# A change to a kernel

A Trainium2 kernel in Tile. Each change is traced through the code before it is run; then its result is given, and at the end why.

## The inputs

From the reference program:

~~~python
D_MODEL = 1024
BATCH = 1
SEQ = 512
DEPTH = 4
CHUNK = 64
N_MIXERS = 3
EPS = 1e-6
POOL_WINDOWS = (2, 4, 8, 16)
N_POOL_GROUPS = len(POOL_WINDOWS)
POOL_GROUP = D_MODEL // N_POOL_GROUPS
SB_HEAD_DIM = 64
SB_HEADS = D_MODEL // SB_HEAD_DIM
Q_BLOCK = 128
S5_GROUP = 16
S5_GROUPS = D_MODEL // S5_GROUP
S5_STATE = 64
S5_DT_MIN = 1e-3
S5_DT_MAX = 1e-1
MEM_LEN = 256
XA_HEADS = 4
XA_HEAD_DIM = D_MODEL // XA_HEADS
D_FF = ((8 * D_MODEL // 3 + 127) // 128) * 128
CONV_WIDTH = 3
N_POOL_LAYERS = (DEPTH + 2) // 3
N_SB_LAYERS = (DEPTH + 1) // 3
N_S5_LAYERS = DEPTH // 3
DEPTH_2 = 2
D_MIX = D_MODEL
N_GROUPS = 4
GROUP_WIDTH = D_MIX // N_GROUPS
HEAD_DIM = 64
GROUP_HEADS = GROUP_WIDTH // HEAD_DIM
MLA_Q_LORA = D_MODEL // 4
MLA_KV_LORA = D_MODEL // 8
MLA_NOPE = HEAD_DIM
MLA_ROPE = HEAD_DIM // 2
MLA_V = HEAD_DIM
ROPE_BASE = 10000.0
DIFF_QK = HEAD_DIM // 2
IDX_HEADS = 8
IDX_DIM = 32
TOPK_MAX = 256
NUM_BUCKETS = 32
MAX_DISTANCE = 128
NORM_EPS = 1e-6
NEG = -1e30
def setup_inputs(seed=0):
    out = dict(first_inputs(seed))
    for name, value in second_inputs(seed + 1).items():
        if name != "x":
            out[name + "_2"] = value
    return out
def setup_inputs(seed=0):
    import zlib
    import numpy as np
    out = dict(_drawn_inputs(seed))
    spreads = {}
    factors = {'s5_a_re': 8.0,
     's5_a_im': 2.996,
     's5_log_dt': 3.078,
     's5_b_re': 3.983,
     's5_b_im': 4.035,
     's5_c_re': 4.004,
     's5_c_im': 4.049,
     'xa_norm_g': 8.0,
     'mem_norm_g': 7.109,
     'ffn_conv_b': 3.369,
     'mla_qa_g_2': 8.0,
     'mla_kva_g_2': 8.0,
     'diff_lambda_2': 4.036,
     'diff_subln_g_2': 3.488}
    for name, (base, spread) in spreads.items():
        noise = np.random.default_rng([zlib.crc32(name.encode()), seed]).standard_normal(out[name].shape)
        drawn = base * np.exp(spread * noise) if base else spread * noise
        out[name] = __import__('jax').numpy.asarray(drawn.astype(out[name].dtype))
    for name, factor in factors.items():
        out[name] = (out[name] * factor).astype(out[name].dtype)
    return out
~~~

## The kernel

This version passes the check below. Parts that the changes do not touch are left out, as marked.

~~~python
import math
from contextlib import ExitStack
import concourse.bass as bass
import concourse.tile as tile
from concourse import mybir
F32 = mybir.dt.float32
F32R = mybir.dt.float32r
BF16 = mybir.dt.bfloat16
I32 = mybir.dt.int32
AF = mybir.ActivationFunctionType
ALU = mybir.AluOpType
PSUM = bass.MemoryType.PSUM
DRAM = bass.MemoryType.DRAM
D, S, MEM, DEPTH, DFF = 1024, 512, 256, 4, 2816
EPS = 1e-6
NEG = -1e30
KB = D // 128
NB = S // 128
FB = DFF // 128
WINDOWS = (2, 4, 8, 16)
VEC = {}
def _vec(name, n):
    VEC[name] = (sum(c for _, c in VEC.values()), n)
for _l in range(DEPTH):
    for _n in ("mixg", "xag", "memg", "ffng"):
        _vec(f"{_n}{_l}", 8)
    for _k in range(3):
        _vec(f"cw{_l}_{_k}", 2 * FB)
    _vec(f"cb{_l}", 2 * FB)
for _j in range(2):
    _vec(f"poolsc{_j}", 8)
# ... lines 32 to 35 left out
    for _k in range(3):
        _vec(f"cv{_j}_{_k}", 2)
_vec("fin", 8)
_vec("fing", 8)
NVEC = sum(c for _, c in VEC.values())
# ... lines 41 to 54 left out
class Ker:
    def __init__(self, ctx, tc, I, out, dbg=None, upto=99):
        self.ctx, self.tc, self.nc, self.I, self.out, self.dbg, self.upto = ctx, tc, tc.nc, I, out, dbg, upto
        nc = self.nc
        P = lambda name, **k: ctx.enter_context(tc.tile_pool(name=name, bufs=1, **k))
        self.cp = P("const")
        self.wp = P("w")
        self.ap_ = P("act")
        self.tp = P("tmp")
        self.psp = P("ps", space=PSUM)
        self.dp = P("dram", space=DRAM)
        self.vec = self.cp.tile([128, NVEC], F32, name="vec")
# ... lines 67 to 75 stand in the diff
        nc.vector.memset(self.ones[:, 2:3], 1.0 / 128)
        nc.vector.memset(self.ones[:, 3:4], 1.0)
    def v(self, name, i):
        o, n = VEC[name]
        assert i < n
        return self.vec[:, o + i:o + i + 1]
    def T(self, shape=(128, 512), dt=F32, bufs=8, tag="t", name="t"):
        return self.tp.tile(list(shape), dt, tag=tag, name=name, bufs=bufs)
    def A(self, shape=(128, 2, 512), dt=F32R, name="a"):
        return self.ap_.tile(list(shape), dt, tag="a", name=name, bufs=18)
    def acc(self, shape=(128, 512), name="acc"):
        return self.psp.tile(list(shape), F32, tag="acc", name=name, bufs=3)
    def pops(self, shape=(128, 512), name="po"):
        return self.psp.tile(list(shape), F32, tag="po", name=name, bufs=1)
    def zps(self, shape=(128, 512), name="z"):
        return self.psp.tile(list(shape), F32, tag="z", name=name, bufs=2)
    def trps(self, shape=(128, 512), name="tr"):
        return self.psp.tile(list(shape), F32, tag="tr", name=name, bufs=2)
    def split(self, hi, lo, src, g=None):
        nc = self.nc
        if g is None:
            nc.scalar.activation(hi, src, AF.Copy)
            nc.vector.tensor_sub(lo, src, hi.bitcast(F32))
        else:
            nc.scalar.activation(hi, src, AF.Copy, scale=g)
            nc.vector.scalar_tensor_tensor(lo, src, g, hi.bitcast(F32), op0=ALU.mult, op1=ALU.subtract)
    def wload(self, ap, n):
        raw = self.wp.tile([128, 1024], F32, tag="wr", name="wr", bufs=2)
        hi = self.wp.tile([128, 1024], F32R, tag="wh", name="wh", bufs=3)
        lo = self.wp.tile([128, 1024], F32R, tag="wl", name="wl", bufs=3)
        self.nc.sync.dma_start(raw[:, :n], ap)
        self.split(hi[:, :n], lo[:, :n], raw[:, :n])
        return hi, lo
    def mm3(self, ps, w, x, first, last):
        t = self.nc.tensor
        t.matmul(ps, w[0], x[0], start=first, stop=False)
        t.matmul(ps, w[0], x[1], start=False, stop=False)
        t.matmul(ps, w[1], x[0], start=False, stop=last)
    def lin(self, ps, wname, m, xs, k0=0):
        W = self.I[wname]
        n = len(xs)
        for p in range(0, n, 8):
            c = min(8, n - p)
            hi, lo = self.wload(W[m][:, (k0 + p) * 128:(k0 + p + c) * 128], c * 128)
            for i in range(c):
                s = slice(i * 128, (i + 1) * 128)
                x = xs[p + i]
                self.mm3(ps, (hi[:, s], lo[:, s]), (x[:, 0, :], x[:, 1, :]), p + i == 0, p + i == n - 1)
    def sumsq(self, blocks):
# ... lines 125 to 127 left out
        for i, b in enumerate(blocks):
# ... lines 129 to 132 left out
            else:
                sq.append(t)
        return sq
    def rsq(self, sq, col, n=S, ncol=1):
        nc = self.nc
        nb = n // 128
        ps = self.trps([128, nb], name="rps")
# ... lines 140 to 148 left out
    def bcast(self, rt, n=S, tag="rb"):
        nc = self.nc
        ps = self.trps([128, n], name="rbps")
        for b in range(n // 128):
            nc.tensor.transpose(ps[:, b * 128:(b + 1) * 128], rt[:, b:b + 1].to_broadcast([128, 128]), self.ident)
        rb = self.T((128, n), tag=tag, name=tag, bufs=2 if tag == "rb" else 1)
        nc.scalar.activation(rb, ps, AF.Copy)
        return rb
    def norm(self, blocks, colname=0):
        sq = self.sumsq(blocks)
        rt = self.rsq(sq, self.ones[:, colname:colname + 1])
        return rt, self.bcast(rt)
    def splits(self, blocks, gname):
        out = []
        for k, b in enumerate(blocks):
            x = self.A(name="xs")
            self.split(x[:, 0, :], x[:, 1, :], b, self.v(gname, k))
            out.append(x)
        return out
    bg = None
    def tick(self, n=1):
        for _ in range(n):
            if self.bg is not None and next(self.bg, 0) == 0:
                self.bg = None
    def dump(self, name, blocks=None):
# ... lines 174 to 218 stand in the diff
            pss = [self.acc([128, 2, 256], name="vps") for _ in range((nb + 1) // 2)]
            for kp in range(2):
                hi, lo = self.wload(self.I[wname][i0 + 2 * q + kp], 1024)
                for k in range(4):
                    kk = kp * 4 + k
                    c = slice(k * 256, (k + 1) * 256)
                    for b in range(nb):
                        t = slice(b * 128, (b + 1) * 128)
                        self.mm3(pss[b // 2][:, b % 2, :], (xs[kk][:, 0, t], xs[kk][:, 1, t]), (hi[:, c], lo[:, c]),
# ... lines 228 to 238 stand in the diff
            if 0 < k < KB - 1:
                nc.gpsimd.tensor_add(sq[0], sq[0], t)
            else:
                sq.append(t)
        rt = self.rsq(sq, self.ones[:, 0:1], n=MEM)
        self.rtm = self.cp.tile([128, 2], F32, name="rtm")
        nc.vector.tensor_copy(self.rtm, rt[:, :2])
        self.rbm = self.bcast(rt, n=MEM, tag="rbm")
    def mem_kv(self, l, kvp):
        nc = self.nc
        K = lambda name, shape: self.T(shape, tag="kvt", name=name, bufs=2)
        ms = []
        for k in range(KB):
            mt = K("mt", (128, MEM))
            nc.sync.dma_start(mt, self.I["mem"][:, k, :])
            if k % 2 == 0:
                x = self.A((128, 2, 2, MEM), name="mx")
            self.split(x[:, k % 2, 0, :], x[:, k % 2, 1, :], mt, self.v(f"memg{l}", k))
            ms.append(x[:, k % 2])
        kt = kvp.tile([128, KB, 2, MEM], F32R, tag="kt", name="kt")
        vt = kvp.tile([128, 2, 2, D], F32R, tag="vt", name="vt")
        def work():
            for mp in range(KB // 2):
                ps = self.acc([128, 2, MEM], name="kps")
                for i in range(2):
                    hi, lo = self.wload(self.I["xa_wk"][l * 8 + 2 * mp + i], 1024)
                    for k in range(KB):
# ... lines 266 to 280 stand in the diff
        _, rb = self.norm(self.h)
        os_ = []
        with self.tc.tile_pool(name=f"xa{l}", bufs=1) as mp:
            def queries(hd):
                qs = []
                for i in range(2):
                    ps = self.acc(name="qps")
                    self.lin(ps, "xa_wq", l * 8 + hd * 2 + i, xs)
                    t = self.T(name="qf")
                    nc.vector.tensor_mul(t, ps, rb)
                    q = self.A(name="q")
                    self.split(q[:, 0, :], q[:, 1, :], t)
                    qs.append(q)
                return qs
            def attend(hd, qs):
                probs = []
                for bp in range(2):
                    z = self.zps([128, 2, MEM], name="xz")
                    for i in range(2):
                        b = 2 * bp + i
                        t = slice(b * 128, (b + 1) * 128)
                        for d in range(2):
                            kk = hd * 2 + d
                            self.mm3(z[:, i, :], (qs[d][:, 0, t], qs[d][:, 1, t]), (kt[:, kk, 0, :], kt[:, kk, 1, :]),
# ... lines 305 to 308 left out
                    p = mp.tile([128, 2, MEM], F32, tag="p", name="p", bufs=4)
# ... lines 310 to 315 left out
                    probs.append(p)
                pts = []
                for mb in range(2):
# ... lines 319 to 322 left out
                    pt = mp.tile([128, 2, S], F32R, tag="pt", name="pt", bufs=2)
                    self.split(pt[:, 0, :], pt[:, 1, :], tr)
                    pts.append(pt)
                for d in range(2):
                    ps = self.pops(name="ops")
                    c = hd * 256 + d * 128
                    for mb in range(2):
                        self.mm3(ps, (vt[:, mb, 0, c:c + 128], vt[:, mb, 1, c:c + 128]),
                                 (pts[mb][:, 0, :], pts[mb][:, 1, :]), mb == 0, mb == 1)
                    o = self.A(name="o")
                    self.split(o[:, 0, :], o[:, 1, :], ps)
                    os_.append(o)
            q = [queries(0), queries(1)]
            attend(0, q[0])
            q.append(queries(2))
            attend(1, q[1])
            q.append(queries(3))
# ... lines 340 to 342 left out
    def project(self, xs, wname, m0, k0=0):
        for m in range(KB):
            ps = self.acc(name="wps")
            self.lin(ps, wname, m0 + m, xs, k0)
            self.nc.vector.tensor_add(self.h[m], ps, self.h[m])
    def ffn(self, l):
        nc = self.nc
        xs = self.splits(self.h, f"ffng{l}")
        _, rb = self.norm(self.h)
        def up(i):
            cs = []
            for part in range(2):
                m = part * FB + i
                ps = self.acc(name="ups")
                self.lin(ps, "ffn_w_up", l * 2 * FB + m, xs)
                u = self.T((128, 2 + S), name="u")
                nc.gpsimd.memset(u[:, 0:2], 0.0)
                nc.vector.tensor_mul(u[:, 2:], ps, rb)
                c = self.T(name="c")
                nc.scalar.activation(c, u[:, 2:], AF.Identity, scale=self.v(f"cw{l}_2", m), bias=self.v(f"cb{l}", m))
                nc.vector.scalar_tensor_tensor(c, u[:, 1:1 + S], self.v(f"cw{l}_1", m), c, op0=ALU.mult, op1=ALU.add)
                nc.vector.scalar_tensor_tensor(c, u[:, 0:S], self.v(f"cw{l}_0", m), c, op0=ALU.mult, op1=ALU.add)
                cs.append(c)
# ... lines 366 to 368 left out
            x = self.A(name="hid")
            self.split(x[:, 0, :], x[:, 1, :], p)
# ... lines 371 to 373 left out
            self.project(hid, "ffn_w_down", l * 8, k0)
        a = [up(i) for i in range(0, 8)]
        b = [up(i) for i in range(8, 12)]
        down(a, 0)
        b += [up(i) for i in range(12, 16)]
        c = [up(i) for i in range(16, 19)]
# ... lines 380 to 386 stand in the diff
        with self.tc.tile_pool(name="sb", bufs=1) as mp:
            one = self.ones[:, 3:4]
# ... lines 389 to 395 stand in the diff
                for part in range(2):
                    ps = self.acc(name="qkps")
                    self.lin(ps, "sb_wqk", part * 8 + pr, xs)
                    t = mp.tile([128, S], F32, tag="qk", name="qk", bufs=4)
                    nc.vector.tensor_mul(t, ps, rb)
                    qk.append(t)
                return qk
            def attend(pr, qk):
                q, k = qk
                po = self.pops()
                for hd in range(2):
                    rows = slice(hd * 64, hd * 64 + 64)
                    head = pr * 2 + hd
                    for qb in range(NB):
                        n = 128 * (qb + 1)
                        z = self.zps([128, n], name="sz")
                        nc.tensor.matmul(z, q[rows, qb * 128:n], k[rows, :n], start=True, stop=False)
                        nc.tensor.matmul(z[:, n - 128:], self.identb, self.sbmask, start=False, stop=True)
# ... lines 414 to 417 left out
                        pc = mp.tile([128, S + 1], F32, tag="pc", name="pc", bufs=2)
                        nc.gpsimd.memset(pc[:, n:n + 1], 1.0)
                        nc.vector.tensor_tensor_scan(pc[:, :n][:, ::-1], om[:, ::-1], one.to_broadcast([128, n]), 1.0,
                                                     op0=ALU.mult, op1=ALU.mult)
                        nc.gpsimd.tensor_mul(beta, beta, pc[:, 1:n + 1])
                        tr = self.trps([128, n], name="atp")
                        for kb in range(qb + 1):
                            c = slice(kb * 128, (kb + 1) * 128)
                            nc.tensor.transpose(tr[:, c], beta[:, c], self.ident)
                        at = self.T((128, n), name="at")
                        nc.vector.tensor_copy(at, tr)
                        for kb in range(qb + 1):
# ... lines 430 to 443 stand in the diff
        V = nc.vector
        self.msc = self.dp.tile([8, 128, 1024], F32, name="msc")
        self.osc = self.dp.tile([8, 128, 8, 128], F32, name="osc")
        self.tfin = self.dp.tile([8, 128, 1024], F32, name="tfin")
        self.tsc = self.dp.tile([64, 16, 240], F32, name="tsc")
        fsc = self.dp.tile([512, 128], F32, name="fsc")
# ... lines 450 to 452 left out
        with self.tc.tile_pool(name="s5p", bufs=1) as mp:
            X = {}
            for n in ("a_re", "a_im", "dt"):
                X[n] = mp.tile([128, 32], F32, name="s5" + n)
                nc.sync.dma_start(X[n], self.I["s5_" + n])
            M = 12582912.0
            def expm1(src, n):
# ... lines 460 to 463 left out
                V.tensor_scalar(k, x, 1.0 / math.log(2.0), M, op0=ALU.mult, op1=ALU.add)
                V.tensor_scalar_add(k, k, -M)
                V.scalar_tensor_tensor(x, k, -0.693359375, x, op0=ALU.mult, op1=ALU.add)
                V.scalar_tensor_tensor(x, k, 2.12194440e-4, x, op0=ALU.mult, op1=ALU.add)
                c = [1.0 / math.factorial(i) for i in range(9)]
                V.tensor_scalar(p, x, c[8], c[7], op0=ALU.mult, op1=ALU.add)
                V.tensor_mul(p, p, x)
                for i in range(6, 0, -1):
                    V.scalar_tensor_tensor(p, p, c[i], x, op0=ALU.add, op1=ALU.mult)
                sI = mp.tile([128, n], I32, tag="e4", name="s")
                V.tensor_scalar(sI, k, 127.0, 8388608.0, op0=ALU.add, op1=ALU.mult)
# ... lines 475 to 478 left out
                V.scalar_tensor_tensor(p, sf, -1.0, p, op0=ALU.add, op1=ALU.add)
                return p, e
            _, dt = expm1(X["dt"], 32)
# ... lines 482 to 485 left out
            mult = [1, 2, 3, 4, 5, 6, 7, 8, 16, 32, 64, 128, 256]
            NM = len(mult)
            ang = mp.tile([128, NM, 32], F32, name="ang")
            mag = mp.tile([128, 8, 32], F32, name="mag")
            for i, m in enumerate(mult):
# ... lines 491 to 493 left out
            yield
# ... lines 495 to 497 left out
            yield
# ... lines 499 to 503 left out
            V.tensor_scalar(sn, af, 1.0 / (2 * math.pi), M, op0=ALU.mult, op1=ALU.add)
# ... lines 505 to 508 left out
            for c in (c1, c2, c3):
                V.scalar_tensor_tensor(af, sn, -c, af, op0=ALU.mult, op1=ALU.add)
# ... lines 511 to 514 left out
            V.tensor_scalar(sn, y2, sc[6], sc[5], op0=ALU.mult, op1=ALU.add)
            V.tensor_mul(sn, sn, y2)
            for i in range(4, 0, -1):
                V.scalar_tensor_tensor(sn, sn, sc[i], y2, op0=ALU.add, op1=ALU.mult)
            V.scalar_tensor_tensor(sn, sn, 1.0, af, op0=ALU.add, op1=ALU.mult)
            yield
            cc = [(-1) ** i / f(2 * i) for i in range(8)]
            V.tensor_scalar(cm, y2, cc[7], cc[6], op0=ALU.mult, op1=ALU.add)
            V.tensor_mul(cm, cm, y2)
            for i in range(5, 0, -1):
                V.scalar_tensor_tensor(cm, cm, cc[i], y2, op0=ALU.add, op1=ALU.mult)
            V.scalar_tensor_tensor(cm, cm, 1.0, sn, op0=ALU.add, op1=ALU.mult)
# ... lines 527 to 533 left out
            pr = mp.tile([128, 9, 32], F32, name="pr")
            pi = mp.tile([128, 9, 32], F32, name="pi")
            V.memset(pr[:, 0, :], 1.0)
            V.memset(pi[:, 0, :], 0.0)
            V.tensor_mul(pr[:, 1:9, :], ex, cos3[:, 0:8, :])
# ... lines 539 to 607 left out
            for pc in range(4):
# ... lines 609 to 661 left out
                for f in range(4):
# ... lines 663 to 669 left out
                    nc.scalar.activation(tp.rearrange("p g (i j) -> p g i j", i=16),
                                         t8.rearrange("p g (j i) -> p g i j", i=16), AF.Copy)
                    nc.sync.dma_start(self.tfin[pc * 2 + f // 2][:, (f % 2) * 512:(f % 2 + 1) * 512],
                                      tp.rearrange("p g x -> p (g x)"))
                    yield
    def s5_tables(self, mp):
        V = self.nc.vector
        self.tbs = []
        for pc in range(4):
            gs = slice(pc * 8, pc * 8 + 8)
# ... lines 680 to 695 left out
            self.tbs.append(tb)
            yield
    def s5_setup(self):
        yield from self.s5_params()
        self.s5ctx = ExitStack()
        mp = self.s5ctx.enter_context(self.tc.tile_pool(name="s5", bufs=1))
        yield from self.s5_tables(mp)
    def s5_mixer(self, l, kvwork):
        nc = self.nc
        V = nc.vector
        usc = self.dp.tile([D, 8, 64], F32, name="usc")
        ysc = self.dp.tile([D, 8, 64], F32, name="ysc")
        with self.s5ctx:
            _, rb = self.norm(self.h)
            for k in range(KB):
                u = self.T((128, 8, 64), name="u5")
                V.scalar_tensor_tensor(u[:, ::-1, :].rearrange("p j c -> p c j"),
                                       self.h[k].rearrange("p (c j) -> p c j", j=8),
                                       self.v(f"mixg{l}", k), rb.rearrange("p (c j) -> p c j", j=8),
                                       op0=ALU.mult, op1=ALU.mult)
                nc.sync.dma_start(usc[k * 128:(k + 1) * 128], u)
            for pc in range(4):
                ms = []
                for hf in range(2):
                    m = self.A((128, 4, 2, 128), F32, name="wm")
                    nc.sync.dma_start(m, self.msc[pc * 2 + hf].rearrange("p (g r q) -> p g r q", g=4, r=2))
                    ms.append(m)
                U = self.A((128, 16, 64), F32, name="U")
                nc.sync.dma_start(U, usc[pc * 256:(pc + 1) * 256].rearrange("(g i) j c -> (i j) g c", i=16))
                gs = slice(pc * 8, pc * 8 + 8)
# ... lines 726 to 729 left out
                vp = [self.zps([128, 8, 64], name="vp") for _ in range(2)]
                for hf in range(2):
                    m = ms[hf]
                    for gl in range(4):
                        for g2 in range(2):
                            rows = slice(64 * g2, 64 * g2 + 64)
                            for r in range(2):
                                nc.tensor.matmul(vp[r][rows, hf * 4 + gl, :], m[:, gl, r, rows],
                                                 U[:, hf * 8 + gl * 2 + g2, :], start=True, stop=True)
                Sx = self.A((128, 2, 8, 64), F32, name="Sx")
# ... lines 740 to 747 left out
                Wx = self.A((128, 2, 512), F32, name="Wx")
                for r in range(2):
                    V.tensor_tensor_scan(Wx[:, r, :], rh.rearrange("p g c -> p (g c)"),
                                         Sx[:, r].rearrange("p g c -> p (g c)"), 0.0, op0=ALU.mult, op1=ALU.add)
                W4 = Wx.rearrange("p r (g c) -> p r g c", c=64)
                X = self.A((128, 2, 8, 64), F32, name="X")
                nc.gpsimd.memset(X[:, :, :, 0:1], 0.0)
                up, dn = slice(0, 64), slice(64, 128)
# ... lines 756 to 767 left out
                yp = [self.trps([128, 8, 64], name="yp") for _ in range(2)]
                for hf in range(2):
                    o = self.A((128, 8, 128), F32, name="wo")
                    nc.sync.dma_start(o, self.osc[pc * 2 + hf])
                    T8 = self.A((128, 8, 128), F32, name="T8")
                    nc.sync.dma_start(T8, self.tfin[pc * 2 + hf].rearrange("p (g q) -> p g q", g=8))
                    for g in range(8):
                        y = yp[g % 2][:, hf * 4 + g // 2, :]
                        nc.tensor.matmul(y, T8[:, g, :], U[:, hf * 8 + g, :], start=True, stop=False)
                        nc.tensor.matmul(y, o[:, g, :], X[:, g % 2, hf * 4 + g // 2, :], start=False, stop=True)
                for g2 in range(2):
                    ys = self.T((128, 8, 64), name="ys")
# ... lines 780 to 786 stand in the diff
                nc.sync.dma_start(y, ysc[k * 128:(k + 1) * 128])
                x = self.A(name="yx")
                pm = lambda a: a.rearrange("p (c j) -> p c j", j=8)
                src = y.rearrange("p j c -> p c j")
                nc.scalar.activation(pm(x[:, 0, :]), src, AF.Copy)
                V.tensor_sub(pm(x[:, 1, :]), src, pm(x[:, 0, :]).bitcast(F32))
                xs.append(x)
            for m in range(KB):
                pg = self.acc(name="pg")
                self.lin(pg, "s5_w_glu", KB + m, xs)
                sg = self.T(name="sg")
                nc.scalar.activation(sg, pg, AF.Sigmoid)
                pv = self.acc(name="pv")
                self.lin(pv, "s5_w_glu", m, xs)
                V.tensor_mul(sg, sg, pv)
                nc.gpsimd.tensor_add(self.h[m], self.h[m], sg)
    def bias_tiles(self, bp):
# ... lines 804 to 806 left out
        nc.sync.dma_start(tb, self.I["rel_bias"])
        rs = self.T((12, 512), name="rs0")
        rs1 = self.T((12, 128), name="rs1")
        for dst, c0, n in ((rs, 0, 512), (rs1, 512, 128)):
            oh = self.T((32, n), name="oh")
            nc.sync.dma_start(oh, self.I["onehot"][:, c0:c0 + n])
            ps = self.zps([12, n], name="rps")
# ... lines 814 to 817 left out
        nc.sync.dma_start(flip, self.I["flip"])
        yield
        for hh in range(12):
            t = self.T(name="tz")
            nc.sync.dma_start(t, bass.AP(tensor=rsc.tensor, offset=rsc.offset + hh * 640, ap=[[1, 128], [1, 512]]))
            ps = self.zps(name="fps")
            nc.tensor.matmul(ps, flip, t, start=True, stop=True)
            b = self.T(name="bz")
            nc.scalar.activation(b, ps, AF.Copy)
            nc.gpsimd.memset(b[0:64, 448:512], NEG)
            nc.sync.dma_start(self.bsc[hh], b)
            yield
# ... lines 830 to 833 left out
    def consts2(self, bp):
# ... lines 835 to 837 left out
        mk = self.T((128, 128), name="mk")
        nc.sync.dma_start(mk, self.I["cmask"])
        self.cmask = bp.tile([128, 128], BF16, name="cmaskb")
        nc.vector.tensor_copy(self.cmask, mk)
        self.blk64 = bp.tile([128, 2], F32, name="blk64")
        nc.sync.dma_start(self.blk64, self.I["blk64"])
        lt = self.T((128, 2, 4, 32), name="lt")
        src = self.I["diff_lambda"]
        nc.sync.dma_start(lt.rearrange("p a b c -> p (a b c)"),
                          bass.AP(tensor=src.tensor, offset=src.offset, ap=[[0, 128], [1, 256]]))
        pr = self.T((128, 2, 2, 32), name="lpr")
        nc.vector.tensor_mul(pr, lt[:, :, 0::2, :], lt[:, :, 1::2, :])
        sm = self.T((128, 2, 2), tag="r8", name="lsm", bufs=2)
        nc.vector.tensor_reduce(sm, pr, axis=mybir.AxisListType.X, op=ALU.add)
# ... lines 852 to 856 left out
    def pv(self, po, rows, qb, p, v, n):
        nc = self.nc
        tr = self.trps([128, n], name="atp")
        for kb in range(qb + 1):
            c = slice(kb * 128, (kb + 1) * 128)
            nc.tensor.transpose(tr[:, c], p[:, c], self.ident)
        at = self.T((128, n), name="at")
        nc.scalar.activation(at, tr, AF.Copy)
        for kb in range(qb + 1):
            c = slice(kb * 128, (kb + 1) * 128)
            nc.tensor.matmul(po[rows, qb * 128:n], v(kb), at[:, c], start=kb == 0, stop=kb == qb)
    def biased_exp(self, z, bias, sm, n):
        nc = self.nc
        e = self.T((128, n), name="be")
        nc.vector.tensor_tensor_reduce(e, z, bias, -1.0, 3e38, op0=ALU.add, op1=ALU.min, accum_out=sm[:, 0:1])
# ... lines 872 to 874 left out
    def diff_attn(self, j, bq, bk, vbc, ob):
        nc = self.nc
        for pr in range(2):
            po = self.pops()
            for hl in range(2):
                head = pr * 2 + hl
                bias = [self.bias(head * 2 + m) for m in range(2)]
                for qb in range(NB):
                    n = 128 * (qb + 1)
                    es = []
                    for m in range(2):
                        rows = slice(hl * 64 + m * 32, hl * 64 + m * 32 + 32)
                        z = self.zps([128, n], name="dz")
                        nc.tensor.matmul(z, bq[rows, pr, qb * 128:n], bk[rows, pr, :n], start=True, stop=True)
                        sm = self.T((128, 8), tag="sm", name="dsm", bufs=6)
                        es.append((self.biased_exp(z, bias[m][:, 512 - n:], sm, n), sm))
# ... lines 891 to 893 left out
                    nc.vector.scalar_tensor_tensor(e0, e0, s0[:, 2:3], e1, op0=ALU.mult, op1=ALU.subtract)
                    self.pv(po, slice(hl * 64, hl * 64 + 64), qb, e0,
# ... lines 896 to 916 left out
    def mla(self, j, qh, kh, va, oa):
        nc = self.nc
        for pr in range(2):
            po = self.pops()
# ... lines 921 to 962 left out
    def dsa(self, j, cq, ck, vbc, sel, oc):
        nc = self.nc
        for pr in range(2):
            po = self.pops()
            for hl in range(2):
                head = pr * 2 + hl
                rows = slice(hl * 64, hl * 64 + 64)
                bt = self.bias(8 + head)
                for qb in range(NB):
# ... lines 972 to 977 left out
                    z = self.zps([128, n], name="cz")
                    nc.tensor.matmul(z, cq[rows, pr, qb * 128:n], ck[rows, pr, :n], start=True, stop=True)
# ... lines 980 to 982 left out
                    self.pv(po, rows, qb, e, lambda kb: vbc[:, kb, 256 + head * 64:256 + head * 64 + 64], n)
                    yield
            nc.scalar.activation(oc[:, pr, :], po, AF.Copy)
    def second(self, bp):
# ... lines 987 to 990 left out
        o1, _ = VEC["fin"]
        o2, _ = VEC["ng0"]
        V.tensor_mul(gg, self.vec[:, o1:o1 + 8], self.vec[:, o2:o2 + 8])
        for j in range(2):
            xs = []
            if j == 0:
                for k in range(KB):
                    x = self.A(name="xs")
                    self.split(x[:, 0, :], x[:, 1, :], self.h[k], gg[:, k:k + 1])
                    xs.append(x)
# ... lines 1001 to 1003 left out
                for k in range(KB):
# ... lines 1005 to 1008 left out
                    else:
                        sq2.append(t)
# ... lines 1011 to 1022 left out
                rb = self.bcast(rt)
                for k in range(KB):
                    V.scalar_tensor_tensor(self.h[k], self.h[k], self.v("fin", k), rb1, op0=ALU.mult, op1=ALU.mult)
            else:
                xs = self.splits(self.h, f"ng{j}")
                rt, rb = self.norm(self.h)
            self.mixer2(j, xs, rt, rb, bp)
            self.dump(f"m2_{j}")
        _, rb = self.norm(self.h)
        for k in range(KB):
            t = self.T(name="fo")
            V.scalar_tensor_tensor(t, self.h[k], self.v("fing", k), rb, op0=ALU.mult, op1=ALU.mult)
            nc.sync.dma_start(self.out[:, k, :], t)
    def mixer2(self, j, xs, rt, rb, bp):
# ... lines 1037 to 1040 left out
        def tick(n):
            for g in list(gens[:n]):
                if next(g, 0) == 0:
                    gens.remove(g)
        def blk(name, dst=None, scale=None, n=3):
            ps = self.acc(name="ps2")
            self.lin(ps, "w_in", j * len(WIN) + WINI[name], xs)
            if dst is None:
                dst = self.T(name="b2")
            if scale is None:
                V.tensor_mul(dst, ps, rb)
            else:
                V.scalar_tensor_tensor(dst, ps, scale, rb, op0=ALU.mult, op1=ALU.mult)
            for _ in range(n):
# ... lines 1055 to 1068 left out
        self.ixp = bp
        gens.append(self.dsa_select(j, qi, ki, wt, sel))
        bq, bk = F("bq"), F("bk")
        for i in range(2):
            blk(f"b_q{i}", bq[:, i, :], 32 ** -0.5, 2)
        for i in range(2):
            blk(f"b_k{i}", bk[:, i, :], None, 2)
# ... lines 1076 to 1082 stand in the diff
            yield from mla_rest()
            yield from dsa_rest()
        st = {}
        def mla_rest():
            oa = st["oa"] = F("oa")
            yield from self.mla(j, st["qh"], st["kh"], st["va"], oa)
        def dsa_rest():
            oc = st["oc"] = F("oc")
            while len(gens) > 1 and gens[0] is not att:
                yield
            yield from self.dsa(j, st["cq"], st["ck"], vbc, sel, oc)
        att = attention()
        gens.append(att)
        cqs, sqs = [], []
        for i in range(2):
# ... lines 1098 to 1100 left out
            sqs.append(sq)
            x = self.A(name="cqx")
            self.split(x[:, 0, :], x[:, 1, :], t, self.v(f"qag{j}", i))
            cqs.append(x)
# ... lines 1105 to 1107 left out
        nc.sync.dma_start(qtab, self.I["qtab"])
        V.tensor_mul(qtab, qtab, rbq)
        hi, lo = self.wload(self.I["mla_w_uq"][j], 1024)
        qh = st["qh"] = [self.A((128, 2, 512), F32, name="qh") for _ in range(2)]
        for m in range(4):
            ps = self.acc(name="uqps")
            for k in range(2):
                c = slice((m * 2 + k) * 128, (m * 2 + k + 1) * 128)
                self.mm3(ps, (hi[:, c], lo[:, c]), (cqs[k][:, 0, :], cqs[k][:, 1, :]), k == 0, k == 1)
# ... lines 1117 to 1120 left out
        x = self.A(name="ckx")
        self.split(x[:, 0, :], x[:, 1, :], t, self.v(f"kvag{j}", 0))
        rk = self.rsq([sq], self.ones[:, 2:3])
        rbk = self.bcast(rk)
        hi, lo = self.wload(self.I["mla_w_ukv"][j], 512)
        kh = st["kh"] = [self.A((128, 2, 512), F32, name="kh") for _ in range(2)]
        for m in range(2):
            ps = self.acc(name="ukps")
            c = slice(m * 128, (m + 1) * 128)
            self.mm3(ps, (hi[:, c], lo[:, c]), (x[:, 0, :], x[:, 1, :]), True, True)
            for i in range(2):
                rows = slice(64 * i, 64 * i + 64)
                V.tensor_mul(kh[m][0:64, i, :], ps[rows], rbk[rows])
        va = st["va"] = F("va", (128, 4, 256))
        for b2 in range(2):
            ps = self.acc([128, 2, 256], name="vaps")
            for i in range(2):
                b = 2 * b2 + i
                tk = slice(b * 128, (b + 1) * 128)
                self.mm3(ps[:, i, :], (x[:, 0, tk], x[:, 1, tk]), (hi[:, 256:512], lo[:, 256:512]), True, True)
                nc.scalar.activation(va[:, b, :], ps[:, i, :], AF.Copy, scale=rk[:, b:b + 1])
        KB_ = blk("KB")
        up = slice(64, 128)
        ct = F("ktab")
        nc.sync.dma_start(ct[up], self.I["ktab"])
# ... lines 1146 to 1158 left out
        for gname in ("b", "a", "c"):
            gt = self.A((128, 2, 512), F32, name="gate")
# ... lines 1161 to 1165 left out
        def finish(gname, i, o):
            p = self.T(name="yp")
            nc.gpsimd.tensor_mul(p, o[:, i, :], gates[gname][:, i, :])
            y = self.A(name="y")
            self.split(y[:, 0, :], y[:, 1, :], p)
            ys[gname, i] = y
        for i in range(2):
            c = blk(f"d_c{i}")
            hh = blk(f"d_h{i}")
            u = self.T((128, 2 + S), name="u")
# ... lines 1176 to 1178 left out
            nc.scalar.activation(cv, u[:, 2:], AF.Copy, scale=self.v(f"cv{j}_2", i))
            V.scalar_tensor_tensor(cv, u[:, 1:1 + S], self.v(f"cv{j}_1", i), cv, op0=ALU.mult, op1=ALU.add)
            V.scalar_tensor_tensor(cv, u[:, 0:S], self.v(f"cv{j}_0", i), cv, op0=ALU.mult, op1=ALU.add)
            ps = self.acc(name="ps2")
            self.lin(ps, "w_in", j * len(WIN) + WINI[f"d_b{i}"], xs)
            V.tensor_mul(c, ps, rb)
# ... lines 1185 to 1189 left out
            y = self.A(name="y")
            self.split(y[:, 0, :], y[:, 1, :], p)
            ys["d", i] = y
        while gens:
            tick(2)
        for gname, o in (("b", ob), ("a", st["oa"]), ("c", st["oc"])):
            for i in range(2):
                finish(gname, i, o)
        self.project([ys[g, i] for g in ("d", "b", "a", "c") for i in range(2)], "w_out", j * 8)
    def first(self):
        nc = self.nc
# ... lines 1201 to 1225 stand in the diff
                self.dump(f"mix{l}")
                if self.upto <= 3 * l + 1:
                    return
                self.cross_attention(l, kt, vt)
                self.dump(f"xa{l}")
                if l == 1:
                    self.bg = self.s5_setup()
# ... lines 1233 to 1248 left out
def body(tc, I, out, dbg=None, upto=99):
    with ExitStack() as ctx:
        Ker(ctx, tc, I, out, dbg, upto).run()
def prep(inputs):
# ... lines 1253 to 1256 left out
    def fm(w):
        w = np.asarray(w)
        K, M = w.shape
        return w.reshape(K // 128, 128, M // 128, 128).transpose(2, 1, 0, 3).reshape(M // 128, 128, K)
    def tm(w):
        w = np.asarray(w)
        K, M = w.shape
        return w.reshape(2, 4, 128, M // 256, 256).transpose(3, 0, 2, 1, 4).reshape(M // 256 * 2, 128, 1024)
    out["x"] = g["x"][0].T.reshape(8, 128, S).transpose(1, 0, 2)
    out["mem"] = g["mem"][0].T.reshape(8, 128, MEM).transpose(1, 0, 2)
    vec = np.zeros((128, NVEC), np.float32)
    def put(name, a):
        o, n = VEC[name]
        vec[:, o:o + n] = col(a)
    for l in range(DEPTH):
        put(f"mixg{l}", g["mix_norm_g"][l])
        put(f"xag{l}", g["xa_norm_g"][l])
        put(f"memg{l}", g["mem_norm_g"][l])
        put(f"ffng{l}", g["ffn_norm_g"][l])
        for k in range(3):
            put(f"cw{l}_{k}", g["ffn_conv_w"][l, k])
        put(f"cb{l}", g["ffn_conv_b"][l])
    for j in range(2):
        put(f"poolsc{j}", g["pool_scale"][j])
        put(f"ng{j}", g["norm_g_2"][j])
        put(f"qag{j}", g["mla_qa_g_2"][j])
        put(f"kvag{j}", g["mla_kva_g_2"][j])
        put(f"subg{j}", np.concatenate([g["diff_subln_g_2"][j]] * 2))
        for k in range(3):
            put(f"cv{j}_{k}", g["conv_w_2"][j, k])
    put("fin", g["final_norm_g"])
    put("fing", g["final_g_2"])
    out["vec"] = vec
    out["ident"] = np.eye(128, dtype=np.float32)
    ic = np.zeros((128, 64), np.float32)
    for gi, win in enumerate(WINDOWS):
        ic[:, 16 * gi:16 * gi + win] = win / np.arange(1, win + 1, dtype=np.float32)
    out["icnt"] = ic
    i = np.arange(128)
    out["sbmask"] = np.where(i[None, :] < i[:, None], 0.0, -30000.0).astype(np.float32)
    pw = g["pool_w"].reshape(2, 2, 2, 2, 128, 2, 128)
    out["pool_w"] = pw.transpose(0, 1, 4, 2, 5, 3, 6).reshape(4, 128, 1024)
    w = g["sb_w_qkv"][0]
    out["sb_wqk"] = fm(w[:, :2048])
    out["sb_wv"] = tm(w[:, 2048:])
    out["sb_wo"] = fm(g["sb_w_o"][0])
    out["xa_wq"] = np.concatenate([fm(a) for a in g["xa_wq"]])
    out["xa_wk"] = np.concatenate([fm(a[:, :D]) for a in g["xa_wkv"]])
    out["xa_wv"] = np.concatenate([tm(a[:, D:]) for a in g["xa_wkv"]])
# ... lines 1306 to 1326 left out
    for l in range(2):
# ... lines 1328 to 1331 left out
        z = np.zeros((D, 56), np.float32)
# ... lines 1333 to 1342 left out
        blocks.append(fm(np.concatenate(cols, axis=1)))
# ... lines 1344 to 1359 left out
    half = 16
# ... lines 1361 to 1385 left out
def kernel(**inputs):
# ... lines 1387 to 1390 left out
    arrays, I = {}, {}
    for name, a in prep(inputs).items():
        arrays[f"in_{name}_dram"] = a
        I[name] = nc.dram_tensor(f"in_{name}_dram", a.shape, mybir.dt.from_np(a.dtype), kind="ExternalInput").ap()
# ... lines 1395 to 1400 left out
~~~

## The check

Each version is built for the chip and then run in the instruction-level simulator with its race detector on. The run must end, and the outputs must be finite and agree with the reference within bounds. A version can fail by a data race, a semaphore race, a deadlock, NaN or inf, wrong values, a read of memory that it has not written, or a refusal by the build. The simulator fills memory that was never written with NaN and refuses most reads of bytes that still belong to an earlier tile. Tile gives a tile its slot at its first write; tiles of one tag take their slots in the order in which the code first writes them, while other ready work may be reordered; a deadlock over slots is found when the kernel is built. The race detector takes semaphore waits and drains, with what follows from them, as order. Queue order serves between TensorE's matmuls and transposes, except in the row-tile case below; on another engine it does not order a compute instruction's write after an earlier compute instruction's read, whatever the distance. It also counts as data races, when nothing orders them, two engines on one PSUM bank and 32-partition quadrant, reads included; two matmuls from different row tiles of one tiling mode into one bank and quadrant; and two Pool instructions in which different Q7 cores both read or both write the same 16 partitions, the cores being counted from each operand's start partition. A wait on an engine's compute instruction covers its earlier compute instructions. Most reads of SBUF or PSUM bytes last written under another tensor's name are refused, padding included.

## Change 1, to the kernel above

~~~diff
--- before.py
+++ after.py
@@ -67,9 +67,11 @@
         self.ident = self.cp.tile([128, 128], F32, name="ident")
         self.ones = self.cp.tile([128, 4], F32, name="ones")
         self.h = [self.cp.tile([128, 512], F32, name=f"h{k}") for k in range(KB)]
-        nc.sync.dma_start(self.vec, I["vec"])
+        nc.sync.dma_start(self.vec[:, :32], I["vec"][:, :32])
         for k in range(KB):
             nc.sync.dma_start(self.h[k], I["x"][:, k, :])
+            if k % 2:
+                self.pool_raw(0, k // 2)
         nc.sync.dma_start(self.ident, I["ident"])
         nc.vector.memset(self.ones[:, 0:1], 1.0 / 1024)
         nc.vector.memset(self.ones[:, 1:2], 1.0 / 256)
@@ -174,45 +176,57 @@
         if self.dbg is not None and name in self.dbg:
             for k, b in enumerate(blocks or self.h):
                 self.nc.sync.dma_start(self.dbg[name][:, k, :], b)
-    def pool_mixer(self, l, j):
-        nc = self.nc
-        _, rb = self.norm(self.h)
+    pool_w = {}
+    def pool_raw(self, j, g):
+        raw = self.T((128, 512), name="pw")
+        self.nc.sync.dma_start(raw, self.I["pool_w"][j * 2 + g // 2][:, (g % 2) * 512:(g % 2 + 1) * 512])
+        self.pool_w[j, g] = raw
+    def pool_mixer(self, l, j, kv):
+        nc = self.nc
         with self.tc.tile_pool(name=f"pool{l}", bufs=1) as mp:
-            for half in range(2):
-                hi, lo = self.wload(self.I["pool_w"][j * 2 + half], 1024)
-                for g2 in range(2):
-                    g = half * 2 + g2
+            pss = []
+            xs = []
+            for g in range(4):
+                if (j, g) not in self.pool_w:
+                    self.pool_raw(j, g)
+                w = mp.tile([128, 2, 512], F32R, tag="pw", name="pw", bufs=2)
+                self.split(w[:, 0, :], w[:, 1, :], self.pool_w[j, g])
+                xs = []
+                for k in range(2):
+                    x = self.A(name="px")
+                    self.split(x[:, 0, :], x[:, 1, :], self.h[2 * g + k], self.v(f"mixg{l}", 2 * g + k))
+                    xs.append(x)
+                for m in range(2):
+                    ps = (self.zps if g < 1 else self.acc)(name="plps")
+                    for k in range(2):
+                        c = slice((m * 2 + k) * 128, (m * 2 + k + 1) * 128)
+                        self.mm3(ps, (w[:, 0, c], w[:, 1, c]), (xs[k][:, 0, :], xs[k][:, 1, :]), k == 0, k == 1)
+                    pss.append(ps)
+                if g == 0:
+                    _, rb = self.norm(self.h)
+                    next(kv, 0)
+                for m in range(2):
+                    kb = 2 * g + m
                     win = WINDOWS[g]
-                    xs = []
-                    for k in range(2):
-                        kb = 2 * g + k
-                        hn = mp.tile([128, 16 + S], F32, tag="hn", name="hn", bufs=3)
-                        nc.gpsimd.memset(hn[:, :16], 0.0)
-                        nc.vector.tensor_mul(hn[:, 16:], self.h[kb], rb)
-                        cur, w = hn, 1
-                        while w < win:
-                            nxt = mp.tile([128, 16 + S], F32, tag="ws", name="ws", bufs=3)
-                            if 2 * w < win:
-                                nc.gpsimd.memset(nxt[:, :16], 0.0)
-                            (nc.vector if w == 1 else nc.gpsimd).tensor_add(
-                                nxt[:, 16:], cur[:, 16:], cur[:, 16 - w:16 + S - w])
-                            cur, w = nxt, 2 * w
-                        nc.vector.tensor_mul(cur[:, 16:16 + win], cur[:, 16:16 + win], self.icnt[:, 16 * g:16 * g + win])
-                        p = mp.tile([128, S], F32, tag="pp", name="pp", bufs=2)
-                        nc.vector.scalar_tensor_tensor(p, cur[:, 16:], 1.0 / win, hn[:, 16:], op0=ALU.mult,
-                                                       op1=ALU.subtract)
-                        x = self.A(name="px")
-                        self.split(x[:, 0, :], x[:, 1, :], p, self.v(f"mixg{l}", kb))
-                        xs.append(x)
-                    for m in range(2):
-                        ps = self.zps(name="plps")
-                        for k in range(2):
-                            c = ((g2 * 2 + m) * 2 + k) * 128
-                            self.mm3(ps, (hi[:, c:c + 128], lo[:, c:c + 128]), (xs[k][:, 0, :], xs[k][:, 1, :]),
-                                     k == 0, k == 1)
-                        kb = 2 * g + m
-                        nc.vector.scalar_tensor_tensor(self.h[kb], ps, self.v(f"poolsc{j}", kb), self.h[kb],
-                                                       op0=ALU.mult, op1=ALU.add)
+                    hn = mp.tile([128, 16 + S], F32, tag="hn", name="hn", bufs=3)
+                    nc.gpsimd.memset(hn[:, :16], 0.0)
+                    nc.vector.scalar_tensor_tensor(hn[:, 16:], pss[kb], self.v(f"poolsc{j}", kb), rb, op0=ALU.mult,
+                                                   op1=ALU.mult)
+                    nc.gpsimd.tensor_sub(self.h[kb], self.h[kb], hn[:, 16:])
+                    cur, w_ = hn, 1
+                    while w_ < win:
+                        nxt = mp.tile([128, 16 + S], F32, tag="ws", name="ws", bufs=2)
+                        if 2 * w_ < win:
+                            nc.gpsimd.memset(nxt[:, :16], 0.0)
+                        (nc.vector if w_ <= 2 else nc.gpsimd).tensor_add(
+                            nxt[:, 16:], cur[:, 16:], cur[:, 16 - w_:16 + S - w_])
+                        cur, w_ = nxt, 2 * w_
+                    nc.vector.tensor_mul(cur[:, 16:16 + win], cur[:, 16:16 + win], self.icnt[:, 16 * g:16 * g + win])
+                    nc.vector.scalar_tensor_tensor(self.h[kb], cur[:, 16:], 1.0 / win, self.h[kb], op0=ALU.mult,
+                                                   op1=ALU.add)
+                    next(kv, 0)
+            for _ in kv:
+                pass
     def tok_major(self, xs, wname, i0, ncols, ntok, put):
         nb = ntok // 128
         for q in range(ncols // 256):
@@ -228,11 +242,12 @@
                                  kk == 0 and b % 2 == 0, kk == 7 and b % 2 == 1)
             for b in range(nb):
                 put(pss[b // 2][:, b % 2, :], b, q * 256, 256)
+            yield
     def mem_norm(self):
         nc = self.nc
         sq = []
         for k in range(KB):
-            mt = self.T((128, MEM), name="mt")
+            mt = self.T((128, MEM), name="mt", tag="kvt", bufs=2)
             nc.sync.dma_start(mt, self.I["mem"][:, k, :])
             t = self.T((128, MEM), name="msq", tag="sq", bufs=2)
             nc.scalar.activation(t, mt, AF.Square)
@@ -266,15 +281,18 @@
                         s = slice(k * 128, (k + 1) * 128)
                         self.mm3(ps[:, i, :], (hi[:, s], lo[:, s]), (ms[k][:, 0, :], ms[k][:, 1, :]), k == 0,
                                  k == KB - 1)
+                if mp == 0 and l == 0:
+                    self.mem_norm()
                 t = K("kf", (128, 2, MEM))
                 nc.vector.tensor_mul(t, ps, self.rbm[:, None, :].to_broadcast([128, 2, MEM]))
                 self.split(kt[:, 2 * mp:2 * mp + 2, 0, :], kt[:, 2 * mp:2 * mp + 2, 1, :], t)
+                yield
             def put(ps, b, c0, n):
                 t = K("vf", (128, n))
                 nc.scalar.activation(t, ps, AF.Copy, scale=self.rtm[:, b:b + 1])
                 self.split(vt[:, b, 0, c0:c0 + n], vt[:, b, 1, c0:c0 + n], t)
-            self.tok_major(ms, "xa_wv", l * 8, D, MEM, put)
-        return kt, vt, work
+            yield from self.tok_major(ms, "xa_wv", l * 8, D, MEM, put)
+        return kt, vt, work()
     def cross_attention(self, l, kt, vt):
         nc = self.nc
         xs = self.splits(self.h, f"xag{l}")
@@ -380,7 +398,7 @@
         down(b, 8)
         c += [up(i) for i in range(19, 22)]
         down(c, 16)
-    def sb_attention(self, l):
+    def sb_attention(self, l, kvwork):
         nc = self.nc
         xs = self.splits(self.h, f"mixg{l}")
         rt, rb = self.norm(self.h)
@@ -389,7 +407,8 @@
             vts = [self.A((128, D), F32, name="v") for _ in range(NB)]
             def put(ps, b, c0, n):
                 nc.scalar.activation(vts[b][:, c0:c0 + n], ps, AF.Copy, scale=rt[:, b:b + 1])
-            self.tok_major(xs, "sb_wv", 0, D, S, put)
+            for _ in self.tok_major(xs, "sb_wv", 0, D, S, put):
+                pass
             os_ = []
             def queries(pr):
                 qk = []
@@ -430,14 +449,24 @@
                             c = slice(kb * 128, (kb + 1) * 128)
                             nc.tensor.matmul(po[rows, qb * 128:n], vts[kb][:, head * 64:head * 64 + 64], at[:, c],
                                              start=kb == 0, stop=kb == qb)
+                if pr % 2 == 0:
+                    of.append(self.A((128, 2, S), F32, name="of"))
+                nc.scalar.activation(of[-1][:, pr % 2, :], po, AF.Copy)
+            def parts(pr):
                 o = self.A(name="o")
-                self.split(o[:, 0, :], o[:, 1, :], po)
+                self.split(o[:, 0, :], o[:, 1, :], of[pr // 2][:, pr % 2, :])
                 os_.append(o)
+            of = []
             qk = queries(0)
             for pr in range(8):
                 nxt = queries(pr + 1) if pr < 7 else None
+                next(kvwork, 0)
+                next(kvwork, 0)
                 attend(pr, qk)
                 qk = nxt
+                if pr > 5:
+                    for p in range(7) if pr == 6 else (7,):
+                        parts(p)
             self.project(os_, "sb_wo", 0)
     def s5_params(self):
         nc = self.nc
@@ -780,7 +809,8 @@
                     nc.scalar.activation(ys, yp[g2], AF.Gelu_apprx_tanh)
                     nc.sync.dma_start(
                         ysc[pc * 256:(pc + 1) * 256].rearrange("(g t i) j c -> t (i j) g c", t=2, i=16)[g2], ys)
-            kvwork()
+            for _ in kvwork:
+                pass
             xs = []
             for k in range(KB):
                 y = self.T((128, 8, 64), name="y5")
@@ -1076,7 +1106,8 @@
         vbc = bp.tile([128, NB, 512], F32, tag="vbc", name="vbc")
         def put(ps, b, c0, n):
             nc.scalar.activation(vbc[:, b, c0:c0 + n], ps, AF.Copy, scale=rt[:, b:b + 1])
-        self.tok_major(xs, "w_in_v", j * 4, 512, S, put)
+        for _ in self.tok_major(xs, "w_in_v", j * 4, 512, S, put):
+            pass
         ob = F("ob")
         def attention():
             yield from self.diff_attn(j, bq, bk, vbc, ob)
@@ -1201,25 +1232,25 @@
         self.mhalf = self.cp.tile([128, 16], F32, name="mhalf")
         nc.vector.memset(self.mhalf, -0.5)
         self.icnt = self.cp.tile([128, 64], F32, name="icnt")
-        nc.sync.dma_start(self.icnt, self.I["icnt"])
         self.identb = self.cp.tile([128, 128], BF16, name="identb")
         nc.vector.tensor_copy(self.identb, self.ident)
-        mk = self.T((128, 128), name="mk")
-        nc.sync.dma_start(mk, self.I["sbmask"])
         self.sbmask = self.cp.tile([128, 128], BF16, name="sbmask")
-        nc.vector.tensor_copy(self.sbmask, mk)
         with self.tc.tile_pool(name="kv", bufs=1) as kvp:
-            self.mem_norm()
             for l in range(DEPTH):
                 if self.upto <= 3 * l:
                     return
                 kt, vt, kvwork = self.mem_kv(l, kvp)
-                if l != 2:
-                    kvwork()
+                if l == 0:
+                    nc.sync.dma_start(self.vec[:, 32:], self.I["vec"][:, 32:])
+                    nc.sync.dma_start(self.icnt, self.I["icnt"])
                 if l % 3 == 0:
-                    self.pool_mixer(l, l // 3)
+                    self.pool_mixer(l, l // 3, kvwork)
+                    if l == 0:
+                        mk = self.T((128, 128), name="mk")
+                        nc.sync.dma_start(mk, self.I["sbmask"])
+                        nc.vector.tensor_copy(self.sbmask, mk)
                 elif l % 3 == 1:
-                    self.sb_attention(l)
+                    self.sb_attention(l, kvwork)
                 else:
                     self.tick(99)
                     self.s5_mixer(l, kvwork)
~~~

### Trace

1. The hunks, in order.
   - `__init__`: `vec` is loaded only in columns 0:32, and `pool_raw(0, k // 2)` runs after odd `k`.
   - `pool_mixer`: matmul first, then pooling. It uses a new `pw` pair in `mp`, `ws` with 2 bufs, PSUM tags `z` and `acc`, and generator `kv`.
   - `tok_major` yields per `q`. `mem_norm`'s `mt` moves from tag `t` to `kvt`.
   - `mem_kv.work` becomes a generator, with `mem_norm` called inside it at `l == 0`, `mp == 0`.
   - `sb_attention` advances `kvwork` twice per head pair. Outputs go to `of` tiles (tag `a`), split later by `parts`.
   - `s5_mixer` and `mixer2` drain their generators.
   - `first`: loads of `vec[:, 32:]`, `icnt` and `sbmask` move.

2. Are the vector columns written before use? `_vec` gives mixg0 0:8, xag0 8:16, memg0 16:24 and ffng0 24:32. `mem_kv(0)` splits at once with `memg0`, which lies in the first load. `poolsc0` lies past 32; `self.vec[:, 32:]` is issued after `mem_kv(0)` and before `pool_mixer`, whose first read of `poolsc` comes later in program order. `icnt` is loaded at the same place and first read by the edge multiply. `sbmask` is written after pool layer 0 and first read in `sb_attention` at layer 1. `identb` still copies an `ident` loaded in `__init__`. All are tracked tile accesses, so the waits follow from the order of the code.

3. Raw pool weights: four `T` tiles of tag `t` (8 slots) are written in `__init__`, leaving four. Each is released by its own `split` at g = 0..3. Until then the printed code takes `kvt`, `sq`, `rb` and `tr`, not `t`; `mem_norm`'s `mt` left `t` with this change. For `j = 1` each raw tile is loaded just before its split. `pool_w` is a class dict, so a second `Ker` in one process would find stale `(1, g)` entries; `body` creates one `Ker`, and `kernel` is left out in part, so nothing printed shows a second.

4. Weight indices: formerly `((g2 * 2 + m) * 2 + k) * 128` in 1024 columns. Now the DMA takes `(g % 2) * 512` and `c` starts at `(m * 2 + k) * 128`. For g=3, m=1, k=1: 512 + 384 = 896, equal to the old (3*2+1)*128 = 896. The same block is read.

5. Does the algebra hold? The old form is W applied to g·(avg(h·rb) − h·rb), then the scale. `rb` varies by token, W acts on channels and the window on tokens. The new form takes `ps` = W(g·h), then `hn` = ps·poolsc·rb, subtracts `hn` from h and adds the window average of `hn`. `hn[:, :16]` is zeroed, and the `icnt` factor win/count is applied on the first `win` tokens before 1/win. Both forms agree up to rounding.

6. Is h overwritten too early? `norm(self.h)` runs at g=0 before the first `tensor_sub` into h. Group g splits h[2g], h[2g+1] before its own update of just those blocks. At g=3, h[6] and h[7] are still original when split. The Pool subtract reads SBUF only; the DVE add then reads and writes the same h, a dependency between two engines that Tile turns into a wait.

7. Window loop with two `ws` slots, win=16: hn→ws0 (w=1)→ws1 (2)→ws0 (4)→ws1 (8). The third needs the first free, and its last reader, the second add, precedes it. `nxt[:, :16]` is zeroed at w=1, 2 and 4, as 2w<16; the w=8 result is read only from 16 on. For win=2 only `hn`'s padding is read. No unwritten byte is read.

8. PSUM: acc 3 + po 1 + z 2 + tr 2 = 8 banks, unchanged. At g=0 the two `z` tiles wait while `norm` uses `tr` and the first `kv` step takes one `acc`. In that step `mem_norm` takes `tr` for `rps` and `rbps`, both freed without needing `z`. At g=1 `acc` holds two tiles; m=0 reads the first, `kv` takes the third, m=1 reads the second, `kv` takes the freed first. `tok_major` at MEM has nb=2, so one `acc`. No cycle forms. The new DVE op has one PSUM input (`pss[kb]`) plus SBUF `rb`, within the one-PSUM-input limit that the Trainium skill gives under PSUM.

9. Generator counts: `work` yields 4 times for `mp` and 4 for `q`, 8 in all. Pool calls next 1 + 8 times, then drains. `sb_attention` calls it 16 times; the eighth, at pr=3, completes the last `put`. The S5 layer drains in a `for`. So `kt` and `vt` are complete before `cross_attention`. `rbm` and `rtm` are written in the first step at l=0, before the `tensor_mul` that reads `rbm`; later layers reuse them.

10. `kvt`, 2 slots: `mem_norm`'s eight `mt` follow the eight of `mem_kv`, each consumed at once (`Square` reads `mt`). `kf` comes after. The PSUM tile `kps` is held meanwhile, and none of `mem_norm` needs `acc`. `rsq`'s interior lines are left out, but its `trps` is printed.

11. Tag `a`, 18 slots, layer 1: `mx` 4, `xs` 8, `vts` 4 make 16. `of[0]` after pr=0 makes 17, `of[1]` after pr=2 makes 18, exactly full. Does anything ask for a nineteenth first? The next is `of[2]` at pr=4, and the eighth `kvwork` step at pr=3 has freed the four `mx`, so 15. `of[3]` at pr=6 makes 16. `queries(7)` precedes `attend(6)`, so `xs` is done when `parts(0..6)` begins: vts 4 + of 4 + os 7 = 15, then 16 with `parts(7)`. `queries` and `kvwork` take no `a` slot, so the full moment passes.

12. Correctness of `of`: at pr=6 `parts(6)` reads `of[3][:, 0]`, written by `attend(6)`; `attend(7)` writes `[:, 1]` and `parts(7)` reads it. `os_` is appended 0..6 then 7, the order `project` expects. `of` is 2*512*4 = 4096 bytes, equal to the slot. The single `po` is now freed by one ScalarE copy, with no DVE reader left.

13. Space: `pool` goes from 3*2112 + 3*2112 + 2*2048 = 16768 to 8192 + 5*2112 = 18752, plus 1984 bytes. `sb`'s pool has at least 4*2048 + 2*2052, and `xa` 8192 + 8192 = 16384. The growth is small, and the total cannot be formed.

14. Weighing: no fault was met on the printed lines. The riskiest new access is the `of` allocation at a full `a` tag; the eighth `next(kvwork, 0)` ahead of `attend(3)` closes it. The remaining doubts are space and left-out lines. The forecast is that the version passes.

Verdict before the run: it passes the check (chance of passing: 83 in 100).

### Result

The version passed the check.

## Why change 1 passed

A near version deadlocked:

~~~text
DeadlockException: Deadlock detected!
Tile o_6000 (needed by I-6001, InstActivation from kernel.py::99) is waiting for a slot of tag 'a' of pool 'act' (bufs=18); all of that tag's slots are held by mx_4511, mx_4520, mx_4529, mx_4538, o_5426, o_5713, v_4616, v_4617, v_4618, v_4619, xs_4547, xs_4550, xs_4553, xs_4556, xs_4559, xs_4562, xs_4565, xs_4568.
Tile po_6134 (needed by I-6150, InstMatmult from kernel.py::450) is waiting for a slot of tag 'po' (without tag= or offset=, a tile's tag is its name) of pool 'ps' (bufs=1); all of that tag's slots are held by po_5847.
[cut]
~~~

From that version to this one:

~~~diff
--- before.py
+++ after.py
@@ -450,15 +450,22 @@
                             nc.tensor.matmul(po[rows, qb * 128:n], vts[kb][:, head * 64:head * 64 + 64], at[:, c],
                                              start=kb == 0, stop=kb == qb)
+                if pr % 2 == 0:
+                    of.append(self.A((128, 2, S), F32, name="of"))
+                nc.scalar.activation(of[-1][:, pr % 2, :], po, AF.Copy)
+            def parts(pr):
                 o = self.A(name="o")
-                self.split(o[:, 0, :], o[:, 1, :], po)
+                self.split(o[:, 0, :], o[:, 1, :], of[pr // 2][:, pr % 2, :])
                 os_.append(o)
+            of = []
             qk = queries(0)
             for pr in range(8):
                 nxt = queries(pr + 1) if pr < 7 else None
                 next(kvwork, 0)
+                next(kvwork, 0)
                 attend(pr, qk)
                 qk = nxt
-            for _ in kvwork:
-                pass
+                if pr > 5:
+                    for p in range(7) if pr == 6 else (7,):
+                        parts(p)
             self.project(os_, "sb_wo", 0)
     def s5_params(self):
~~~

The tight place for this change is tag `a` with 18 slots in layer 1. Four `mx`, eight `xs` and four `vts` make 16, and `of[0]` and `of[1]` fill it.

The next request is `of[2]` at `pr == 4`. `work` yields eight times, and the two `next(kvwork, 0)` lines per pair make the eighth call at `pr == 3`. That call holds the last matmuls reading `mx`, so four slots come free with no later work needed.

The near version wrote one `o` per pair, kept until `project`, and advanced `kvwork` once. Its message lists exactly 4 `mx`, 2 `o`, 4 `v` and 8 `xs`, so `o_6000` is the third `o`, at `pr == 2`, after three calls. `split(..., po)` was the reader that frees `po`, so `po_6134` waited for `po_5847`. The later `queries` and `kvwork` steps, which would release `xs` and `mx`, are written behind that pair; that they were held up there is likely, as the message is cut.

Pairing the outputs in `of` moves the third request from `pr == 2` to `pr == 4`, and doubling the calls finishes `mx` before it. Either alone still meets a full tag with `mx` unread (5 or 6 calls made); not run. The rule, a slot at first write and in code order per tag, is the stated check's; the counts come from the code.

On a chip. No chip run of this version is shown, and a pass in the simulator leaves that open.

The trace in hindsight. The forecast was right. Step 11 decided it, with step 9 supplying the eighth call.

Step 11 overcounts later. "`of[3]` at pr=6 makes 16": `queries(7)` is the last reader of `xs` and comes earlier, so code order gives 8. "vts 4 + of 4 + os 7 = 15, then 16": `parts(0)` to `parts(5)` have finished `of[0]` to `of[2]`, giving 12, and 9 at `parts(7)`, where `vts` is finished too. Both errors are on the safe side.

Steps 3, 10 and 13 leaned on left-out lines: the tag used inside `sumsq`, the middle of `rsq`, and the space total. The pass settles these for this build.

To carry over. When a change interleaves a background generator with a loop that takes long-lived slots of a full tag, count the held slots at each request and check that the generator step holding the last read of the older tiles is written before the request that exceeds the tag.
